# A change to a kernel

A Trainium2 kernel in raw Bass. Each change is traced through the code before it is run; then its result is given, and at the end why.

## The inputs

From the reference program:

~~~python
D_MODEL = 2048
BATCH = 1
SEQ = 512
DEPTH = 1
DEC_BATCH = 8
DEC_SEQ = 1
PAST_LEN = 256
PAGE_SIZE = 128
HEAD_DIM = 64
N_HEADS = 16
D_ATTN = N_HEADS * HEAD_DIM
D_CONV = D_MODEL - D_ATTN
CONV_W = 3
DIL_STEPS = 128
DILATIONS = (1, 4, 16)
WINDOWS = tuple(DIL_STEPS * d for d in DILATIONS)
W_MAX = max(WINDOWS)
N_BUCKETS = 32
MAX_EXACT = N_BUCKETS // 2
MAX_DIST = W_MAX
D_FF = ((8 * D_MODEL + 2) // 3 + 255) // 256 * 256
D_PLE = 256
EPS = 1e-6
SPLITS = [D_ATTN, 2 * D_ATTN, 3 * D_ATTN, 3 * D_ATTN + D_CONV, 3 * D_ATTN + 2 * D_CONV]
D_IN = 3 * D_ATTN + 3 * D_CONV
kernel_name = "hymba_dilated_swa_shortconv_step"
_drawn_inputs = setup_inputs
def setup_inputs(seed: int = 0) -> dict:
    key = jax.random.key(seed)
    ks = jax.random.split(key, 24)
    f32 = jnp.float32
    nrm = lambda k, shape, s=1.0: jax.random.normal(k, shape, f32) * s
    gain = lambda k, shape: 1.0 + 0.05 * jax.random.normal(k, shape, f32)
    L_buf = min(W_MAX, PAST_LEN)
    return {
        "x_prompt": nrm(ks[0], (BATCH, SEQ, D_MODEL)),
        "x_sample": nrm(ks[1], (DEC_BATCH, DEC_SEQ, D_MODEL)),
        "p_prompt": nrm(ks[2], (DEPTH, BATCH, SEQ, D_PLE)),
        "p_sample": nrm(ks[3], (DEPTH, DEC_BATCH, DEC_SEQ, D_PLE)),
        "cache_k": nrm(ks[4], (DEPTH, DEC_BATCH, L_buf, N_HEADS, HEAD_DIM)),
        "cache_v": nrm(ks[5], (DEPTH, DEC_BATCH, L_buf, N_HEADS, HEAD_DIM)),
        "state_conv": nrm(ks[6], (DEPTH, DEC_BATCH, CONV_W - 1, D_CONV)),
        "rel_bias": nrm(ks[7], (N_BUCKETS, N_HEADS), 0.5),
        "g_mix": gain(ks[8], (DEPTH, D_MODEL)),
        "w_in": nrm(ks[9], (DEPTH, D_MODEL, D_IN), D_MODEL ** -0.5),
        "q_norm": gain(ks[10], (DEPTH, HEAD_DIM)),
        "k_norm": gain(ks[11], (DEPTH, HEAD_DIM)),
        "conv_w": nrm(ks[12], (DEPTH, CONV_W, D_CONV), CONV_W ** -0.5),
        "g_attn_out": gain(ks[13], (DEPTH, D_ATTN)),
        "g_conv_out": gain(ks[14], (DEPTH, D_CONV)),
        "w_out": nrm(ks[15], (DEPTH, D_ATTN + D_CONV, D_MODEL), (D_ATTN + D_CONV) ** -0.5),
        "g_ffn": gain(ks[16], (DEPTH, D_MODEL)),
        "w_gate": nrm(ks[17], (DEPTH, D_MODEL, D_FF), D_MODEL ** -0.5),
        "w_up": nrm(ks[18], (DEPTH, D_MODEL, D_FF), D_MODEL ** -0.5),
        "w_down": nrm(ks[19], (DEPTH, D_FF, D_MODEL), D_FF ** -0.5),
        "g_ple": gain(ks[20], (DEPTH, D_MODEL)),
        "w_ple_gate": nrm(ks[21], (DEPTH, D_MODEL, D_MODEL), D_MODEL ** -0.5),
        "w_ple_proj": nrm(ks[22], (DEPTH, D_PLE, D_MODEL), D_PLE ** -0.5),
    }
def setup_inputs(seed=0):
    import zlib
    import numpy as np
    out = dict(_drawn_inputs(seed))
    spreads = {}
    factors = {'g_ple': 21.502}
    for name, (base, spread) in spreads.items():
        noise = np.random.default_rng([zlib.crc32(name.encode()), seed]).standard_normal(out[name].shape)
        drawn = base * np.exp(spread * noise) if base else spread * noise
        out[name] = __import__('jax').numpy.asarray(drawn.astype(out[name].dtype))
    for name, factor in factors.items():
        out[name] = (out[name] * factor).astype(out[name].dtype)
    return out
~~~

## The kernel

This version passes the check below. Parts that the changes do not touch are left out, as marked.

~~~python
from contextlib import ExitStack
import numpy as np
import concourse.bass as bass
from concourse import mybir
F32 = mybir.dt.float32
F32R = mybir.dt.float32r
ALU = mybir.AluOpType
ACT = mybir.ActivationFunctionType
X = mybir.AxisListType.X
P = 128
D_MODEL, SEQ, DEC, PAST = 2048, 512, 8, 256
HEADS, HD = 16, 64
# ... lines 13 to 19 left out
T = SEQ + DEC
HALF = T // 2
KT = D_MODEL // P
KA = D_ATTN // P
KC = D_CONV // P
QB = SEQ // P
KU = 8
UNIT = KU * P
RAW, HILO = 2, 4
KP2 = KT // 2
EARLY = KP2 // 2
FT = D_FF // P
PAIRS = FT
TURN = 4
DOWN = ((4,), (7, 7), (8, 7), (6, 5))
CHUNKS = len(DOWN)
KCACHE = PAST // P
# ... lines 37 to 40 left out
KINDS = (V_, K_, Q_, H_, C_, B_)
PAIR_UNITS = 2 * len(KINDS)
U_CONV = KA * PAIR_UNITS
U_ATTN = U_CONV + KT
U_G = U_ATTN + KT
G_UNITS = 7 * PAIRS
U_D = U_G + G_UNITS
# ... lines 48 to 52 left out
T_CONV = KA * len(KINDS)
T_ATTN = T_CONV + KT
T_D = T_ATTN + KT
# ... lines 56 to 61 left out
SQ_X = 0
SQ_CONV = SQ_X + 2 * (KC + KA - 1)
SQ_ATTN = SQ_X + 2 * (KC + KA)
SQ_FFN = SQ_ATTN
SQ_PLE = SQ_FFN + 2 * KT
N_X, N_CONV, N_ATTN, N_FFN, N_PLE = range(1, 6)
CONSTANTS = 13
# ... lines 69 to 75 stand in the diff
def bucket_table():
    dist = SEQ - 1 - np.arange(BIAS_W)
    n = np.maximum(dist, 1)
# ... lines 79 to 81 left out
    count = sum(((dist >= 0) & (dist % d == 0) & (dist <= d * DIL_STEPS)).astype(int) for d in DILATIONS)
# ... lines 83 to 90 left out
class Span:
    def __init__(self, first, per=0, turn=0):
        assert first % HILO == 0 and per % HILO == 0
        self.first, self.per, self.turn = first, per, turn
    def count(self, u):
        return self.turn * self.per + (self.first + u + 1)
    def landed(self, u):
        first = self.first - G_UNITS if self.first >= U_D else self.first
        return self.turn * (16 * self.per // RAW) + 16 * ((first + u) // RAW + 1)
def build(nc, cache_k, cache_v, state_conv, rel_bias, w_in, w_out, w_down, w_ple_gate, w_gate, w_up,
# ... lines 101 to 108 left out
    def sem(name):
        return ctx.enter_context(nc.semaphore(name))
# ... lines 111 to 118 left out
    rstd = sb("rstd", [P, T])
    gsq = sb("gsq", [P, T])
# ... lines 121 to 131 left out
    hid = sb("hid", [P, KT, T], scope=lower)
# ... lines 133 to 139 left out
    v_t = sb("v_t", [P, T], scope=mix)
    k_t = sb("k_t", [P, T], scope=mix)
    q_t = sb("q_t", [P, T], scope=mix)
# ... lines 143 to 194 left out
    after = ExitStack()
# ... lines 196 to 200 left out
    def halves(tile):
        return tile.rearrange("p (h t) -> p h t", h=2)
# ... lines 203 to 234 left out
    aux = ctx.enter_context(nc.psum_tensor("aux", [P, 4, 512], F32))
    BANK_S, BANK_D, BANK_T, BANK_O = range(4)
    def bank(at):
# ... lines 238 to 248 stand in the diff
    s_whi = sem("weights_hi_written")
    s_wlo = sem("weights_split")
    s_unit = sem("unit_multiplied")
    s_read = sem("product_read")
    s_x = sem("operand_tile_split")
    s_xhi = sem("operand_hi_written")
    l_table, l_state = sem("table_landed"), sem("state_landed")
# ... lines 256 to 262 stand in the diff
    s_qk, s_cols = sem("qk_normed"), sem("sample_cols")
    s_qkhi, s_khi2, s_qk2 = sem("qk_hi"), sem("k_hi_doubled"), sem("qk_split")
    s_nat, s_vhi, s_v2 = sem("v_transposed"), sem("v_hi"), sem("v_split")
    s_u, s_tap, s_conv = sem("u_ready"), sem("conv_tap"), sem("conv_ready")
    s_ident, s_sqs, s_zero, s_pad = (sem("identity_cleared"), sem("squares_step"), sem("squares_cleared"),
# ... lines 268 to 281 left out
    s_xspread = sem("first_rstd_transposed")
    s_xwide = sem("first_rstd_spread")
    s_wv = sem("cached_values_times_prob")
    s_nsum, s_nroot, s_ninv = sem("norm_summed"), sem("norm_root"), sem("norm_rstd")
    l_res = [sem(f"residual_landed{i}") for i in range(2)]
    s_h = sem("h_tile_summed")
    s_hsq, s_hsum = sem("h_tile_squared"), sem("h_squares_added")
    s_sig, s_f, s_fhi = sem("sigmoid"), sem("hidden_step"), sem("hidden_hi")
# ... lines 290 to 296 stand in the diff
    s_hi_a, s_hi_b = sem("late_hi_even_top"), sem("late_hi_odd")
    s_lo_a, s_lo_b = sem("late_split_even_top"), sem("late_split_odd")
    s_b12, s_parts, s_xphi, s_xp = (sem("half_scaled"), sem("parts_added"), sem("parts_hi"), sem("parts_split"))
    s_sum, s_cp, s_ev, s_c11, s_sc = (sem("blocks_added"), sem("products_copied"), sem("products_combined"),
# ... lines 301 to 310 left out
    def _(sp):
        def load(at, u, w, k0, nk, tile, width=P):
            if not (at.first + u < RAW):
                sp.wait_ge(s_wlo, at.count(u) - RAW)
                sp.sem_inc(s_freed, 1)
            sp.dma_start(wraw[:, u % RAW, 0:nk * width],
                         w[bass.ds(tile, 1), :, k0 * width:(k0 + nk) * width].squeeze(0)).then_inc(landed[u % RAW], 16)
        def load_x(g):
            sp.dma_start(hid[:, g * XP:(g + 1) * XP, :], x_tiles[:, g * XP:(g + 1) * XP, :]).then_inc(l_x[g], 16)
        def pair(at, j, first=False):
# ... lines 321 to 332 stand in the diff
        for part, m0 in enumerate((KT // 2, 0)):
            with sp.Fori(0, 2) as i:
                at = Span(U_CONV + part * KT // 2, 4, i)
                for b in range(4):
                    load(at, b, w_out, KA, KC, i * 4 + (m0 + b))
        with sp.Fori(0, KT // 4) as i:
# ... lines 339 to 341 left out
        def block(to, w, row, parity, tile, landed_at):
            sp.dma_start(to, w[bass.ds(tile + row, 1), :, parity * UNIT:(parity + 1) * UNIT].squeeze(0)
                         ).then_inc(landed_at, 16)
        def block_pair(i, first=False, last=False):
            for e, w in enumerate((w_gate, w_up)):
                if not (first and e == 0):
                    sp.wait_ge(s_sum, i * 8 + 4 * e)
                    sp.sem_inc(s_freed, 1)
# ... lines 350 to 356 left out
                if not (first and e == 0):
                    sp.wait_ge(s_wlo, i * 14 + (U_G + 7 * e - 7 + 5))
                    sp.sem_inc(s_freed, 1)
# ... lines 360 to 363 left out
        sp.wait_ge(s_o, 2 * KA)
        sp.wait_ge(s_out, 4 * KA)
        block_pair(0, first=True)
        with sp.Fori(1, PAIRS // 2 - 1) as i:
            block_pair(i)
# ... lines 369 to 375 stand in the diff
        sp.wait_ge(d_flo[0], 16)
        sp.wait_ge(d_flo[1], 16)
        for u in range(2):
            load(Span(U_D), u, w_down, 0, DOWN[0][0], u)
        for n in range(DOWN[0][0]):
            load_hidden(0, n)
        for m in range(2, KT):
            load(Span(U_D), m, w_down, 0, DOWN[0][0], m)
            if m == 4:
                sp.wait_ge(s_unit, U_D)
# ... lines 386 to 404 stand in the diff
        for i in range(KT // PT):
            load(Span(U_PLE), i, w_ple_proj, 0, KP, i, PT * P)
        with sp.Fori(0, KT // 2) as i:
# ... lines 408 to 411 left out
        sp.wait_ge(s_y, KT * 2)
        sp.dma_start(y_tiles[:, KT - 1, :], hid[:, KT - 1, :]).then_inc(d_last, 16)
    @block.tensor
    def _(pe):
        mm = nc.tensor.matmul
        def unit(at, u, operand, tiles, slot, first, last, ready=None, between=None, n0=0, signal=True, to=None):
            pe.wait_ge(s_wlo, at.count(u))
            to = acc_of(slot) if to is None else to
# ... lines 420 to 448 left out
        def attention(a, g, final=False):
# ... lines 450 to 517 left out
        def heads(j, a, g):
            if g == 8:
# ... lines 520 to 522 left out
                else:
                    pe.wait_ge(s_xwide, 1)
# ... lines 525 to 528 left out
                pe.wait_ge(s_sq, 2 * j + 2)
                spread_sum(headsum, sq).then_inc(s_ssq, 1)
            if g == 10:
# ... lines 532 to 538 stand in the diff
                done.then_inc(s_nat, 1)
            if g == 11 and a is not None:
                pe.wait_ge(s_out, 4 * a + 2)
        def pair(at, j, a):
            for g in range(PAIR_UNITS):
                n = g // 2
                if g % 2 == 0 and (a is not None or n >= 2):
# ... lines 546 to 556 stand in the diff
                                            ident[:, :])
                    nc.tensor.transpose(aux[:, BANK_D, 0:DEC], gsq[0:DEC, QB:QB + 1].broadcast_to([DEC, P]),
                                        ident[0:DEC, 0:DEC]).then_inc(s_xspread, 1)
                if a is not None:
                    attention(a, g)
# ... lines 562 to 564 left out
        for h in range(2):
            done = mm(aux[0:HEADS, BANK_S + h, 0:BIAS_W // 2], rel[:, :],
# ... lines 567 to 572 left out
        for i in range(2):
            pe.wait_ge(s_read, T_CONV + i - 1)
            unit(at, i, mixed, range(KC - 1), i, True, False, (s_x, KT + 1) if i == 0 else None, signal=False)
        unit(at, 0, mixed, (KC - 1,), 0, False, True, (s_x, KT + KC), n0=KC - 1)
        pe.wait_ge(s_sqs, SQ_CONV)
# ... lines 578 to 581 left out
        pe.wait_ge(s_ninv, N_CONV)
        pe.wait_ge(s_biased, 8 * (KA - 1))
        for b in range(QB):
            nc.tensor.transpose(aux[:, BANK_S, b * P:(b + 1) * P], gsq[:, b:b + 1].broadcast_to([P, P]), ident[:, :])
        nc.tensor.transpose(aux[:, BANK_D, 0:DEC], gsq[0:DEC, QB:QB + 1].broadcast_to([DEC, P]),
                            ident[0:DEC, 0:DEC]).then_inc(s_wide, 1)
        for i in range(2, KT):
            if i == 2:
                pe.wait_ge(s_v2, KA)
                pe.wait_ge(s_o, 2 * (KA - 1))
                unit(at, i, mixed, range(KC), None, True, True, to=spare)
                pe.wait_ge(s_wide, 2)
# ... lines 594 to 604 stand in the diff
            at = Span(U_ATTN, 4, i)
            for b in range(4):
                pe.wait_ge(s_read, i * 4 + (T_ATTN + b - 1))
                unit(at, b, mixed, range(KC, KT), b % 2, True, True, (s_x, KT + KC + 1) if b == 0 else None)
        def triple(to, w, u, p):
# ... lines 610 to 613 left out
            mm(to, w_h, hi, start=p == 0, stop=False)
            mm(to, w_h, lo, start=False, stop=False)
# ... lines 616 to 620 left out
        def first_products(at):
            for u in range(4):
                pe.wait_ge(s_wlo, at.count(u))
                if u in (0, 3):
                    pe.wait_ge(s_read, T_D - 1 + u // 3)
# ... lines 626 to 645 left out
        def gate_up(at, it, r, fresh=False):
# ... lines 647 to 649 left out
            for u in range(4 if first else 0, 7):
# ... lines 651 to 654 left out
                if u == 1:
                    pe.wait_ge(s_ev, it * 24 + (6 * r - 2))
                if u == 2:
                    pe.wait_ge(s_cp, it * 8 + (2 * r + 1))
                if u == 3:
                    pe.wait_ge(s_ev, it * 24 + 6 * r)
                if u == 5:
                    pe.wait_ge(s_ev, it * 24 + (6 * r + 1))
                if u == 6:
                    pe.wait_ge(s_ev, it * 24 + (6 * r + 2))
# ... lines 665 to 670 left out
        with pe.Fori(1, PAIRS // TURN) as it:
            for r in range(TURN):
                gate_up(Span(U_G, 7 * TURN, it), it, r)
# ... lines 674 to 699 stand in the diff
        for i in range(KT // PT):
            pe.wait_ge(s_wlo, at.count(i))
            for n in range(PT):
# ... lines 703 to 705 left out
                pe.wait_ge(s_read, T_PLE + m - 1)
                for kt in range(KP):
                    at_n = slice((kt * PT + n) * P, (kt * PT + n + 1) * P)
                    for h in range(2):
                        done = products(acc[:, m % 2, h, 0:HALF], whi[:, i % HILO, at_n], wlo[:, i % HILO, at_n],
# ... lines 711 to 715 left out
        pe.wait_ge(s_sqs, SQ_PLE)
        spread_sum(ones, acc_h).then_inc(s_nsum, 1)
        def gate(i):
            at = Span(U_GATE, 4, i)
            for b in range(2):
                pe.wait_ge(s_read, i * 2 + (T_GATE + b - 1))
# ... lines 722 to 726 left out
    def _(act):
        on = nc.scalar.activation
        def split(at, u, width=UNIT):
            act.wait_ge(landed[u % RAW], at.landed(u))
            if not (at.first + u < HILO):
                act.wait_ge(s_unit, at.count(u) - HILO)
            on(whi[:, u % HILO, 0:width], wraw[:, u % RAW, 0:width], ACT.Copy).then_inc(s_whi, 1)
        def root_of(tile, width):
            return on(halves(tile[:, :]), aux_sum, ACT.Sqrt, bias=EPS, scale=1.0 / width)
        def attention(a, g):
            if 1 <= g <= 8:
                c = g - 1
                w = (c % QB + 1) * P
                act.wait_ge(s_pt, 8 * a + (c + 1))
                if c >= 2:
                    act.wait_ge(s_pv, 4 * a + c // 2)
                on(pthi[:, 0:c % QB + 1, c % 2, :], aux[:, BANK_T, 0:w].rearrange("p (k f) -> p k f", f=P), ACT.Copy
                   ).then_inc(s_pthi, 1)
            if g <= 7:
                w = (g % QB + 1) * P
                act.wait_ge(s_nmax, 8 * a + (g + 1))
                on(prob[:, g % 2, 0:w], prob[:, g % 2, 0:w], ACT.Exp, bias=stats[:, 0:1],
                   accum_out=stats[:, 1:2]).then_inc(s_exp, 1)
            if g == 5:
                act.wait_ge(s_row, 5 * a + 2)
                on(row[:, :], row[:, :], ACT.Exp, bias=row_stats[:, 0:1], accum_out=row_stats[:, 1:2]
                   ).then_inc(s_sexp, 1)
        def q_hi(j):
            act.wait_ge(s_qk, 2 * j + 2)
            on(q_both[0][0:HD, :], q_t[0:HD, 0:SEQ], ACT.Copy)
            on(q_both[1][HD:P, :], q_t[HD:P, 0:SEQ], ACT.Copy).then_inc(s_qkhi, 1)
        def heads(j, a, g, last):
            if g == 7:
                if a is not None:
# ... lines 761 to 767 stand in the diff
                if a is not None:
                    act.wait_ge(s_qk, 2 * j)
                root_of(qk_rstd, HD).then_inc(s_root, 1)
                act.wait_ge(s_read, 6 * j + 3)
                on(sq[:, :], q_t[:, :], ACT.Square).then_inc(s_sq, 1)
                act.wait_ge(s_qk, 2 * j + 1)
                if a is not None:
# ... lines 775 to 786 left out
            if g == 10:
                act.wait_ge(s_nat, j + 1)
                if a is not None:
                    act.wait_ge(s_pv, 4 * a + 4)
                    act.wait_ge(s_v2, j)
                on(vhi[:, :, :], aux[:, BANK_T, :].rearrange("p (b f) -> p b f", b=QB), ACT.Copy).then_inc(s_vhi, 1)
                if not last:
                    q_hi(j)
# ... lines 795 to 804 stand in the diff
                       ).then_inc(s_nroot, 1)
                if a is not None:
                    attention(a, g)
# ... lines 808 to 813 left out
        def conv_hi(c):
            operand_hi(c, hid[:, KA + c, :], ROWS["conv"] + c).then_inc(s_xhi, 1)
# ... lines 816 to 822 stand in the diff
        for t in range(KT):
            if t % XP == 0:
                act.wait_ge(l_x[t // XP], 16)
            operand_hi(t, hid[:, t, :], ROWS["mix"] + t).then_inc(s_xhi, 1)
            if t == 4:
                act.wait_ge(s_table, 1)
                on(bias_sb.rearrange("h (a w) -> h a w", a=2), aux[0:HEADS, BANK_S:BANK_D + 1, 0:BIAS_W // 2], ACT.Copy
                   ).then_inc(s_bias, 1)
            if t in START_SPLITS:
                split(FIRST, START_SPLITS.index(t))
        split(FIRST, 2)
        split(FIRST, 3)
        def square_x(t):
            if t > 2:
                act.wait_ge(s_xadd, t - 2)
            on(x_sum if t == 0 else tmp[:, t % 2, :], hid[:, t, :], ACT.Square).then_inc(s_xsq, 1)
# ... lines 839 to 841 left out
        pair(Span((KA - 1) * PAIR_UNITS), KA - 1, KA - 2, last=True)
# ... lines 843 to 845 left out
        for i in range(KT):
            if i == 0:
                act.wait_ge(s_nsum, N_CONV)
                on(gsq[:, 0:QB], aux[:, BANK_D, 0:QB], ACT.Sqrt, bias=EPS, scale=1.0 / D_CONV)
                on(gsq[0:DEC, QB:QB + 1], aux[0:DEC, BANK_D, QB:QB + 1], ACT.Sqrt, bias=EPS, scale=1.0 / D_CONV
                   ).then_inc(s_nroot, 1)
# ... lines 852 to 866 stand in the diff
            w = 7 * r + v
            nn = it * 4 + r
            if v == 0:
                act.wait_ge(l_11, nn * 16 + 16)
                source = block_11
            elif v == 2:
                act.wait_ge(l_12, nn * 16 + 16)
                source = block_12
            elif v == 4:
                act.wait_ge(l_22[r % 2], it * 32 + (r // 2 * 16 + 16))
                source = block_22(r)
            else:
                act.wait_ge(s_sum, it * 16 + (4 * r + {1: 2, 3: 1, 5: 4, 6: 3}[v]))
                source = sum_2 if v in (1, 6) else sum_1
            act.wait_ge(s_unit, at.count(w) - HILO)
            on(whi[:, w % HILO, :], source, ACT.Copy).then_inc(s_whi, 1)
        def half_scaled(p):
# ... lines 884 to 887 left out
            on(b12[:, p % 2, :], hid[:, 2 * p, HALF:T], ACT.Copy, scale=cols[:, g0:g0 + 1]).then_inc(s_b12, 1)
# ... lines 889 to 899 left out
        def square_h(i):
# ... lines 901 to 903 left out
            on(acc_h if i == 0 else gsq[:, :], hid[:, i, :], ACT.Square).then_inc(s_hsq, 1)
# ... lines 905 to 931 left out
        def gate_up(at, it, r, fresh=False, last=False):
# ... lines 933 to 935 left out
            for u in range(7):
# ... lines 937 to 943 left out
                if u == 2:
                    if r % 2 == 0:
                        if not fresh:
                            act.wait_ge(d_flo[r // 2], it * 16)
                        to = gate_set[:, 0, 0:HALF]
                    else:
                        if not (fresh and r == 1):
                            act.wait_ge(s_f, i * 3 - 1)
                        to = up_t[:, 0, 0:HALF]
                    on(to, first_to(2) if first else bank(Z_), ACT.Copy).then_inc(s_cp, 1)
# ... lines 954 to 961 left out
                if first and u == 4:
                    act.wait_ge(s_nsum, N_FFN)
                    root_of(rstd, D_MODEL).then_inc(s_nroot, 1)
                if r % 2 == 1 and u == 0:
# ... lines 966 to 968 left out
                    else:
                        act.wait_ge(s_f, i * 3)
                        act.wait_ge(d_fhi, i * 16)
                    on(sig_t[:, :, :], gate_set, ACT.Sigmoid).then_inc(s_sig, 1)
                if r % 2 == 0 and u == 1 and not first:
                    hidden_hi(it * 2 + r // 2 - 1, tmp[:, (r // 2 + 1) % 2 * 2:(r // 2 + 1) % 2 * 2 + 2, :])
        def hidden_hi(i, source):
            act.wait_ge(s_f, i * 3 + 2)
            on(sig_t[:, :, :].bitcast(F32R), source, ACT.Copy).then_inc(s_fhi, 1)
        for r in range(TURN):
            gate_up(Span(U_G), 0, r, fresh=True)
        with act.Fori(1, PAIRS // TURN - 1) as it:
            for r in range(TURN):
                gate_up(Span(U_G, 7 * TURN, it), it, r)
        it = PAIRS // TURN - 1
# ... lines 984 to 994 stand in the diff
        act.wait_ge(s_f, PAIRS // 2 * 3)
        for b in range(4):
            first_copy(KT // 4 - 1, b)
            split(Span(U_CHUNK[1] - 4), HILO + b)
        for c in range(1, CHUNKS):
            if c == CHUNKS - 1:
                act.wait_ge(l_p, 16)
                act.wait_ge(s_unit, U_CHUNK[c])
                for t in range(KP):
                    on(p_slot(t)[:, 0, :], p_t[:, t, :], ACT.Copy).then_inc(s_phi, 1)
            with act.Fori(0, KT // 2) as i:
# ... lines 1006 to 1008 left out
                for b in range(2):
                    split(at, HILO + 2 + b)
                    if c == CHUNKS - 1:
                        m = i * 2 + b
                        act.wait_ge(s_read, i * 2 + (T_PLE - KT + b + 1))
# ... lines 1014 to 1018 left out
        root_of(rstd, D_MODEL).then_inc(s_nroot, 1)
        def gate(i, last_turn=False):
            at = Span(U_GATE, 4, i)
            for b in range(2):
                if not last_turn:
                    split(at, HILO + 2 * b)
                act.wait_ge(s_read, i * 2 + (T_GATE + b + 1))
                on(act_t[:, :], res[:, 0, :], ACT.Sigmoid).then_inc(s_sig, 1)
# ... lines 1027 to 1032 left out
    def _(dve):
        V = nc.vector
        def split(at, u, width=UNIT):
            dve.wait_ge(s_whi, at.count(u))
            V.tensor_tensor(wlo[:, u % HILO, 0:width], wraw[:, u % RAW, 0:width],
                            whi[:, u % HILO, 0:width].bitcast(F32), ALU.subtract).then_inc(s_wlo, 1)
        def scaled(out, slot, by, source=None):
            return V.tensor_tensor(halves(out), acc_of(slot) if source is None else source, halves(by[:, :]), ALU.mult)
# ... lines 1041 to 1043 left out
        def attention(a, g, final=False):
# ... lines 1045 to 1104 left out
            if g == 7:
# ... lines 1106 to 1109 left out
                for t in range(KCACHE):
                    V.tensor_tensor(cached(t), cached(t), p_cols[:, t, :].rearrange("p (b e) -> p b e", b=DEC)
                                    .unsqueeze(3).broadcast_to([P, DEC, 2, HD]), ALU.mult).then_inc(s_wv, 1)
                dve.wait_ge(s_wv, 3 * a + 2)
                V.tensor_tensor(cached(0), cached(0), cached(1), ALU.add).then_inc(s_wv, 1)
            if g == 8:
                V.tensor_tensor(out_s[:, :, :], qkv_s[:, 2, :].unsqueeze(2).broadcast_to([P, DEC, 2]),
                                p_cols[:, KCACHE, :].rearrange("p (b e) -> p b e", b=DEC), ALU.mult).then_inc(s_out, 1)
            if g == 10:
# ... lines 1119 to 1122 left out
                V.tensor_tensor(out_s[:, :, :], out_s[:, :, :],
                                aux[:, BANK_D, 0:DEC].unsqueeze(2).broadcast_to([P, DEC, 2]), ALU.add).then_inc(s_out, 1)
                dve.wait_ge(s_out, 4 * a + 2)
                for e in range(2):
                    V.tensor_copy(hid[e * HD:(e + 1) * HD, a, SEQ:T], out_s[e * HD:(e + 1) * HD, :, e]).then_inc(s_out, 1)
        def cached(t):
            return kv.rearrange("p (b t) (e d) -> p t b e d", t=KCACHE, e=2)[:, t, :, :, :]
        def keys_times_q(e):
            part = kv.rearrange("p (b t) f -> p b t f", t=KCACHE)[:, 4 * e:4 * e + 4, :, :]
            return V.tensor_tensor(part, part, aux[:, BANK_D, :].rearrange("p (b f) -> p b f", b=4)
                                   .unsqueeze(2).broadcast_to([P, 4, KCACHE, P]), ALU.mult)
        def norm_q(j, a):
            norm_head(q_t, ROWS["q"], 2 * j + 1)
            V.tensor_copy(qkv_s[:, 0, :], q_t[:, SEQ:T]).then_inc(s_cols, 1)
            if a is not None:
                dve.wait_ge(s_out, 4 * a + 1)
            V.tensor_copy(qkv_s[:, 2, :], v_t[:, SEQ:T]).then_inc(s_cols, 1)
        def q_lo(j):
            dve.wait_ge(s_qkhi, 2 * j + 2)
            for e in range(2):
                rows, others = slice(e * HD, (e + 1) * HD), slice((1 - e) * HD, (2 - e) * HD)
                done = V.tensor_tensor(q_both[e][others, :], q_t[rows, 0:SEQ], q_both[e][rows, :].bitcast(F32),
                                       ALU.subtract)
            done.then_inc(s_qk2, 1)
        def v_lo(j):
            dve.wait_ge(s_vhi, j + 1)
# ... lines 1149 to 1170 stand in the diff
            if g == 1:
                dve.wait_ge(s_unit, 12 * j + 2)
                if a is None:
                    V.tensor_copy(halves(v_t[:, :]), acc_of(0)).then_inc(s_read, 1)
                else:
                    dve.wait_ge(d_v, 16 * j)
                    scaled(v_t[:, :], 0, rstd).then_inc(s_read, 1)
            if g == 3:
                dve.wait_ge(s_unit, 12 * j + 4)
                if a is None:
                    V.tensor_copy(halves(k_t[:, :]), acc_of(1)).then_inc(s_read, 1)
                else:
                    dve.wait_ge(d_k, 16 * j)
# ... lines 1184 to 1196 stand in the diff
                    dve.wait_ge(s_conv, j)
                scaled(conv[:, :], 1, rstd).then_inc(s_read, 1)
            if g == 9:
                dve.wait_ge(s_unit, 12 * j + 10)
                scaled(gate_t[:, :], 0, rstd).then_inc(s_read, 1)
                dve.wait_ge(s_read, 6 * j + 5)
                if a is not None:
                    dve.wait_ge(d_u, 16 * j)
                V.tensor_tensor(u_t[:, 2:2 + T], conv[:, :], gate_t[:, :], ALU.mult).then_inc(s_u, 1)
                if not last:
                    norm_q(j, a)
            if g == 8:
                norm_head(k_t, ROWS["k"], 2 * j)
                V.tensor_copy(qkv_s[:, 1, :], k_t[:, SEQ:T]).then_inc(s_cols, 1)
# ... lines 1211 to 1221 left out
            if g == 11:
                dve.wait_ge(s_unit, 12 * j + 12)
                scaled(gate_t[:, :], 1, rstd).then_inc(s_read, 1)
# ... lines 1225 to 1227 left out
                dve.wait_ge(s_read, 6 * j + 6)
                dve.wait_ge(s_tap, 5 * j + 5)
                V.tensor_tensor(hid[:, j + KA, :], conv[:, :], gate_t[:, :], ALU.mult).then_inc(s_conv, 1)
# ... lines 1231 to 1264 left out
        def conv_lo(c):
            dve.wait_ge(s_xhi, KT + c + 1)
            operand_lo(c, hid[:, KA + c, :], ROWS["conv"] + c).then_inc(s_x, 1)
# ... lines 1268 to 1275 left out
        for t in range(KT):
            dve.wait_ge(s_xhi, t + 1)
            operand_lo(t, hid[:, t, :], ROWS["mix"] + t).then_inc(s_x, 1)
# ... lines 1279 to 1290 left out
        for i in range(KT):
            m = (KA + i) % KT
            if i == 0:
                dve.wait_ge(s_nroot, N_CONV)
                V.reciprocal(gsq[:, 0:QB], gsq[:, 0:QB])
                V.reciprocal(gsq[0:DEC, QB:QB + 1], gsq[0:DEC, QB:QB + 1]).then_inc(s_ninv, 1)
                dve.wait_ge(s_wide, 1)
                V.tensor_copy(rstd[:, 0:SEQ], aux[:, BANK_S, :])
                V.tensor_copy(rstd[:, SEQ:T], aux[:, BANK_D, 0:DEC]).then_inc(s_wide, 1)
                dve.wait_ge(s_wide, 2)
            else:
                split(at, i + HILO)
            dve.wait_ge(s_unit, U_CONV + i + 1)
            if i > 0:
                dve.wait_ge(s_h, i)
            scaled(act_t[:, :], i % 2, rstd, spare if i == 2 else None).then_inc(s_read, 1)
            dve.wait_ge(s_read, T_CONV + i + 1)
            dve.wait_ge(l_res[i % 2], 16 * (i // 2 + 1))
            V.tensor_tensor(hid[:, m, :], act_t[:, :], res[:, i % 2, :], ALU.add).then_inc(s_h, 1)
            if i == 0:
                split(at, HILO)
# ... lines 1312 to 1320 stand in the diff
            if i == KT - 1:
                dve.wait_ge(s_nroot, N_ATTN)
                V.reciprocal(rstd_attn[:, :], rstd_attn[:, :]).then_inc(s_ninv, 1)
# ... lines 1324 to 1344 left out
        def block_lo(at, r, v):
            w = 7 * r + v
            source = (block_11, sum_2, block_12, sum_1, block_22(r), sum_1, sum_2)[v]
# ... lines 1348 to 1359 left out
        def parts_added(p):
# ... lines 1361 to 1366 left out
            to, half, g1_minus = sums_of(p), b12[:, p % 2, :], odd_minus[:, p:p + 1]
# ... lines 1368 to 1584 left out
    def _(pool):
# ... lines 1586 to 1605 left out
        def attention(a, fresh=False):
            load_values(a)
            if fresh:
                store_skew(8, 10)
                store_skew(10, 12)
            pool.wait_ge(s_row, 5 * a + 1)
            apart()
            load_bias(a + 1)
            if fresh:
                store_skew(12, 14)
            pool.wait_ge(s_spv, a + 1)
            apart()
            load_keys(a + 1)
            if fresh:
                store_skew(14, 16)
            pool.wait_ge(s_biased, 8 * a + 8)
            apart()
            if fresh:
                pool.wait_ge(d_skew, 16 * 4)
            load_skew(a + 1)
            pool.wait_ge(s_o, 2 * a + 2)
            pool.wait_ge(s_out, 4 * a + 4)
            add_squares(acc_attn, hid[:, a, :], 4 * a + (SQ_X + 2))
        def store_rows(j):
            pool.wait_ge(s_read, 6 * j + 1)
            apart()
            pool.dma_start(v_tiles[:, bass.ds(j, 1), :].squeeze(1), v_t[:, :]).then_inc(d_v, 16)
            pool.wait_ge(s_qk, 2 * j + 1)
            apart()
            pool.dma_start(k_tiles[:, bass.ds(j, 1), :].squeeze(1), k_t[:, :]).then_inc(d_k, 16)
            pool.wait_ge(s_u, j + 1)
            apart()
            pool.dma_start(u_tail[:, bass.ds(j, 1), :].squeeze(1), u_t[:, SEQ:T + 2]).then_inc(d_u, 16)
# ... lines 1639 to 1662 left out
        pool.wait_ge(s_xspread, 1)
        for n in range(1, 4):
# ... lines 1665 to 1671 stand in the diff
        def pair(a, fresh=False):
            attention(a, fresh)
            store_rows(a + 1)
            pool.wait_ge(s_conv, a + 2)
            add_squares(acc_conv, hid[:, a + (KA + 1), :], 4 * a + (SQ_X + 4))
        pair(0, fresh=True)
        pool.wait_ge(d_skew2, 64)
        with pool.Fori(1, KA - 1) as a:
            pair(a)
        for i in range(KT):
            if i < 2:
                pool.wait_ge(s_conv, KC)
            else:
                pool.wait_ge(s_h, i - 1)
# ... lines 1686 to 1692 stand in the diff
        pool.wait_ge(d_v, 16 * KA)
        pool.wait_ge(d_k, 16 * KA)
        pool.wait_ge(d_u, 16 * KA)
        for m in range(KT):
            pool.wait_ge(s_h, m + (KT + 1))
            if m % 4 == 3:
                pool.dma_start(h_dram[:, m - 3:m + 1, :], hid[:, m - 3:m + 1, :]).then_inc(d_h[m // 4], 16)
        def store_hidden(i, s):
            pool.wait_ge(s_f, i * 3 + 3)
            apart()
            pool.dma_start(f_dram[:, bass.ds(i * 2, 2), 0, :], sig_t[:, :, :]).then_inc(d_fhi, 16)
            pool.dma_start(f_dram[:, bass.ds(i * 2, 2), 1, :], tmp[:, 2 * s:2 * s + 2, :]
                           ).then_inc(d_flo[s], 16)
# ... lines 1706 to 1722 left out
        pool.wait_ge(d_flo[0], 16 * (PAIRS // 4))
# ... lines 1724 to 1729 left out
        pool.wait_ge(d_flo[1], 16 * (PAIRS // 4))
# ... lines 1731 to 1787 left out
~~~

## The check

Each version is built for the chip and then run in the instruction-level simulator with its race detector on. The run must end, and the outputs must be finite and agree with the reference within bounds. A version can fail by a data race, a semaphore race, a deadlock, NaN or inf, wrong values, a read of memory that it has not written, or a refusal by the build. The simulator fills memory that was never written with NaN and refuses most reads of bytes that still belong to an earlier tile.

## Change 1, to the kernel above

~~~diff
--- before.py
+++ after.py
@@ -69,7 +69,7 @@
 PIECES = 8
 XP = KT // PIECES
 START_SPLITS = (1, 8)
-X_SQUARES = (range(0, 5), range(5, 10), range(10, KT))
+X_SQUARES = (range(0, 4), range(4, 8), range(8, 12), range(12, KT))
 X_OF = (0, 3, 1, 4, 5, 6, 2)
 Z_, X_, Y_, W_ = (0, 0), (0, 1), (1, 0), (1, 1)
 BANK_OF = (Z_, X_, Z_, Y_, W_, X_, Y_)
@@ -238,11 +238,13 @@
         return acc[:, at[0], at[1], 0:HALF]
     def pair_of(tile):
         return tile.rearrange("p n (h t) -> p n h t", h=2)
+    def first_down(m):
+        return (spare, spare_low, acc_of(0), acc_of(1))[m]
     def first_to(u):
         return aux[:, BANK_T, 0:HALF] if u == 2 else bank(BANK_OF[u])
     def acc_of(slot):
         return acc[:, slot, :, 0:HALF]
-    spare = aux[:, BANK_T:BANK_O + 1, 0:HALF]
+    spare, spare_low = aux[:, BANK_T:BANK_O + 1, 0:HALF], aux[:, BANK_S:BANK_D + 1, 0:HALF]
     aux_sum = (aux.rearrange("p b f -> p (b f)")[:, 0:2 * (1024 - HALF)]
                .rearrange("p (h t) -> p h t", h=2)[:, :, 0:HALF])
     landed = [sem(f"unit_landed{i}") for i in range(RAW)]
@@ -256,7 +258,7 @@
     l_x = [sem(f"x_tiles_landed{g}") for g in range(PIECES)]
     l_gains = sem("gains_landed")
     s_const, s_table, s_bias = sem("constants"), sem("bias_gathered"), sem("bias_rows")
-    s_xsq, s_xadd, s_vk = sem("x_squared"), sem("x_squares_added"), sem("first_vk_scaled")
+    s_xsq, s_xadd, s_vkq = sem("x_squared"), sem("x_squares_added"), sem("first_vkq_scaled")
     d_bias, d_skew, d_rows = sem("bias_stored"), sem("skew_stored"), sem("row_bias_stored")
     d_state = sem("old_state_passed_on")
     s_sq, s_ssq, s_root, s_inv = sem("squared"), sem("heads_summed"), sem("root_ready"), sem("inverse_ready")
@@ -290,7 +292,7 @@
     d_h = [sem(f"h_stored{g}") for g in range(4)]
     d_fhi, d_flo = sem("hidden_hi_stored"), [sem(f"hidden_lo_stored{i}") for i in range(2)]
     l_f0 = [sem(f"first_hidden_landed{n}") for n in range(DOWN[0][0])]
-    l_f = [sem(f"hidden_landed{c}") for c in range(CHUNKS)]
+    l_f = [[sem(f"hidden_landed{c}_{part}") for part in range(len(DOWN[c]))] for c in range(CHUNKS)]
     l_11, l_21, l_12 = sem("block11_landed"), sem("block21_landed"), sem("block12_landed")
     l_22 = [sem(f"block22_landed{i}") for i in range(2)]
     s_minus = sem("odd_columns_negated")
@@ -321,12 +323,12 @@
             for n, kind in enumerate(KINDS):
                 load(at, 2 * n, w_in, 0, KU, j + kind // P)
                 if first and n == 0:
-                    load_x(1)
-                    load_x(3)
+                    load_x(2)
                 load(at, 2 * n + 1, w_in, KU, KU, j + kind // P)
                 if first and n == 0:
-                    load_x(5)
-                    load_x(7)
+                    load_x(4)
+                    load_x(6)
+        load_x(0)
         pair(FIRST, 0, first=True)
         with sp.Fori(0, KA - 1) as a:
             pair(Span(PAIR_UNITS, PAIR_UNITS, a), a + 1)
@@ -369,7 +371,7 @@
         block_pair(PAIRS // 2 - 1, last=True)
         def load_hidden(c, n):
             sp.dma_start(f_slot(c, n).bitcast(F32), f_dram[:, F_CHUNK[c] + n, :, :]
-                         ).then_inc(l_f[c] if c else l_f0[n], 16)
+                         ).then_inc(l_f[c][n // DOWN[c][0]] if c else l_f0[n], 16)
         sp.wait_ge(s_wlo, U_D)
         sp.wait_ge(s_sum, 4 * PAIRS)
         sp.wait_ge(d_fhi, 16 * 2)
@@ -386,19 +388,20 @@
                 sp.wait_ge(s_ev, 6 * PAIRS)
                 sp.wait_ge(d_flo[0], 16 * 5)
                 sp.wait_ge(d_flo[1], 16 * 4)
-            for n in {4: (0,), 5: (1,), 6: (2,), 7: (3, 4), 8: (5,), 9: (6,), 10: (7,), 11: (8, 9)}.get(
-                    m, (m - 2,) if m > 11 else ()):
-                if n == 7:
-                    sp.wait_ge(d_fhi, 16 * (PAIRS // 2))
-                load_hidden(1, n)
-        sp.wait_ge(d_flo[0], 16 * (PAIRS // 4))
-        sp.wait_ge(d_flo[1], 16 * (PAIRS // 4))
+            if m >= 5:
+                load_hidden(1, m - 5)
+            if m == 12:
+                sp.wait_ge(d_fhi, 16 * (PAIRS // 2))
+                sp.wait_ge(d_flo[0], 16 * (PAIRS // 4))
+                sp.wait_ge(d_flo[1], 16 * (PAIRS // 4))
         for c in range(1, CHUNKS):
             after = sum(DOWN[c + 1]) if c + 1 < CHUNKS else 0
             for i in range(KT // 2):
                 at = Span(U_CHUNK[c] + 4 * i)
                 for b in range(4):
                     part = b // 2
+                    if c == 1 and i == 0 and b > 0:
+                        load_hidden(1, 10 + b)
                     load(at, b, w_down, F_CHUNK[c] + part * DOWN[c][0], DOWN[c][part], 2 * i + b % 2)
                     if b % 2 == 1 and 2 * i + part - 1 in range(after):
                         load_hidden(c + 1, 2 * i + part - 1)
@@ -532,7 +535,7 @@
                 if a is not None:
                     pe.wait_ge(s_pt2, 8 * a + 8)
                 else:
-                    pe.wait_ge(s_vk, 2)
+                    pe.wait_ge(s_vkq, 3)
                 pe.wait_ge(s_read, 6 * j + 3)
                 for b in range(QB):
                     done = nc.tensor.transpose(aux[:, BANK_T, b * P:(b + 1) * P], v_t[:, b * P:(b + 1) * P], ident[:, :])
@@ -546,11 +549,11 @@
                     pe.wait_ge(s_read, 6 * j + (n - 1))
                 unit(at, g, mixed, range(g % 2 * KU, (g % 2 + 1) * KU), n % 2, g % 2 == 0, g % 2 == 1,
                      (s_x, g * KU + 1) if a is None and g < 2 else None)
-                if a is None and g == 2:
+                if a is None and g == 5:
                     pe.wait_ge(s_bias, 1)
                     pe.wait_ge(s_xadd, KT - 1)
                     column_sums(x_sum).then_inc(s_nsum, 1)
-                if a is None and g == 4:
+                if a is None and g == 6:
                     pe.wait_ge(s_ninv, N_X)
                     for b in range(QB):
                         nc.tensor.transpose(aux[:, BANK_S, b * P:(b + 1) * P], gsq[:, b:b + 1].broadcast_to([P, P]),
@@ -594,11 +597,9 @@
             else:
                 pe.wait_ge(s_read, T_CONV + i - 1)
                 unit(at, i, mixed, range(KC), i % 2, True, True)
-            if i == 3:
-                pe.wait_ge(s_read, T_CONV + 3)
-            if 2 <= i <= PAIR_UNITS + 1:
-                attention(KA - 1, i - 2, final=True)
-            if i == 14:
+            if 3 <= i <= PAIR_UNITS + 2:
+                attention(KA - 1, i - 3, final=True)
+            if i == KT - 1:
                 pe.wait_ge(s_sqs, SQ_ATTN)
                 spread_sum(ones, acc_attn).then_inc(s_nsum, 1)
         with pe.Fori(0, 4) as i:
@@ -674,26 +675,25 @@
         def down_units(c, part):
             n0 = sum(DOWN[c][:part])
             return lambda n: f_slot(c, n), range(n0, n0 + DOWN[c][part])
+        pe.wait_ge(s_nroot, N_FFN)
         for b in range(4):
-            if b < 2:
-                pe.wait_ge(s_ev, 6 * PAIRS - 2 * (1 - b))
-            if b == 0:
+            if b >= 2:
                 pe.wait_ge(s_cp, 2 * PAIRS)
-            else:
-                pe.wait_ge(s_read, T_D + b - 1)
+                pe.wait_ge(s_ev, 6 * PAIRS)
             unit(Span(U_D), b, *down_units(0, 0), b % 2, True, True,
-                 between=(lambda n: pe.wait_ge(l_f0[n], 16)) if b == 0 else None)
+                 between=(lambda n: pe.wait_ge(l_f0[n], 16)) if b == 0 else None, to=first_down(b))
         with pe.Fori(1, KT // 4) as i:
             for b in range(4):
                 pe.wait_ge(s_read, i * 4 + (T_D + b - 1))
                 unit(Span(U_D, 4, i), b, *down_units(0, 0), b % 2, True, True)
         for c in range(1, CHUNKS):
-            pe.wait_ge(l_f[c], 16 * sum(DOWN[c]))
             with pe.Fori(0, KT // 2) as i:
                 at = Span(U_CHUNK[c], 4, i)
+                pe.wait_ge(l_f[c][0], 16 * DOWN[c][0])
                 for b in range(2):
                     pe.wait_ge(s_read, i * 2 + (T_D + c * KT + b - 1))
                     unit(at, b, *down_units(c, 0), b, True, False)
+                pe.wait_ge(l_f[c][1], 16 * DOWN[c][1])
                 for b in range(2):
                     unit(at, 2 + b, *down_units(c, 1), b, False, True)
         at = Span(U_PLE)
@@ -761,7 +761,7 @@
                     act.wait_ge(s_ssq, 2 * j)
                 act.wait_ge(s_read, 6 * j + 3)
                 if a is None:
-                    act.wait_ge(s_vk, 2)
+                    act.wait_ge(s_vkq, 3)
                 on(sq[:, :], k_t[:, :], ACT.Square).then_inc(s_sq, 1)
             if g == 8:
                 act.wait_ge(s_ssq, 2 * j + 1)
@@ -795,10 +795,10 @@
         def pair(at, j, a, last=False):
             for g in range(PAIR_UNITS):
                 split(at, g + HILO)
-                if a is None and g < 3:
+                if a is None and g < 4:
                     for t in X_SQUARES[g]:
                         square_x(t)
-                if a is None and g == 3:
+                if a is None and g == 5:
                     act.wait_ge(s_nsum, N_X)
                     on(gsq[:, 0:QB], aux[:, BANK_D, 0:QB], ACT.Sqrt, bias=EPS, scale=1.0 / D_MODEL)
                     on(gsq[0:DEC, QB:QB + 1], aux[0:DEC, BANK_D, QB:QB + 1], ACT.Sqrt, bias=EPS, scale=1.0 / D_MODEL
@@ -816,7 +816,7 @@
         def operand_hi(m, source, gain):
             return on(mixed(m)[:, 0, :], source, ACT.Copy, scale=cols[:, gain:gain + 1])
         act.dma_start(cols[:, :], gains).then_inc(l_gains, 16)
-        for g in range(0, PIECES, 2):
+        for g in range(1, PIECES, 2):
             act.dma_start(hid[:, g * XP:(g + 1) * XP, :], x_tiles[:, g * XP:(g + 1) * XP, :]).then_inc(l_x[g], 16)
         act.dma_start(state_t[:, :, :], old_state).then_inc(l_state, 16)
         act.wait_ge(l_gains, 16)
@@ -852,15 +852,15 @@
             split(at, i + HILO)
             if i == 1:
                 q_hi(KA - 1)
-            if 2 <= i <= PAIR_UNITS + 1:
-                attention(KA - 1, i - 2)
+            if 3 <= i <= PAIR_UNITS + 2:
+                attention(KA - 1, i - 3)
             if i < KA - 1:
                 operand_hi(KC + i, hid[:, i, :], ROWS["attn"] + i).then_inc(s_xhi, 1)
-            if i == 12:
+            if i == 13:
                 act.wait_ge(s_o, 2 * KA)
                 act.wait_ge(s_out, 4 * KA)
                 operand_hi(KT - 1, hid[:, KA - 1, :], ROWS["attn"] + KA - 1).then_inc(s_xhi, 1)
-            if i == 14:
+            if i == KT - 1:
                 act.wait_ge(s_nsum, N_ATTN)
                 root_of(rstd_attn, D_ATTN).then_inc(s_nroot, 1)
         def block_hi(at, it, r, v):
@@ -984,11 +984,14 @@
         for r in range(TURN):
             gate_up(Span(U_G + 7 * TURN * it), it, r, last=r == TURN - 1)
         hidden_hi(PAIRS // 2 - 1, tmp[:, 2:4, :])
-        def first_copy(i, b):
+        def first_copy(i, b, source=None):
             m = i * 4 + b
             act.wait_ge(s_unit, m + (U_D + 1))
-            on(halves(hid[:, m, :]), acc_of(b % 2), ACT.Copy).then_inc(s_read, 1)
-        with act.Fori(0, KT // 4 - 1) as i:
+            on(halves(hid[:, m, :]), acc_of(b % 2) if source is None else source, ACT.Copy).then_inc(s_read, 1)
+        for b in range(4):
+            first_copy(0, b, first_down(b))
+            split(Span(U_D), HILO + b, DOWN[0][0] * P)
+        with act.Fori(1, KT // 4 - 1) as i:
             for b in range(4):
                 first_copy(i, b)
                 split(Span(U_D, 4, i), HILO + b, DOWN[0][0] * P)
@@ -1149,22 +1152,13 @@
             V.tensor_tensor(vlo[:, :, :], aux[:, BANK_T, :].rearrange("p (b f) -> p b f", b=QB),
                             vhi[:, :, :].bitcast(F32), ALU.subtract).then_inc(s_v2, 1)
         def heads(j, a, g, last):
-            if a is None and g < 3:
+            if a is None and g < 4:
                 for t in X_SQUARES[g]:
                     if t > 0:
                         dve.wait_ge(s_xsq, t + 1)
                         if t > 1:
                             dve.wait_ge(s_xadd, t - 1)
                         V.tensor_tensor(x_sum, x_sum, tmp[:, t % 2, :], ALU.add).then_inc(s_xadd, 1)
-            if a is None and g == 3:
-                dve.wait_ge(s_nroot, N_X)
-                V.reciprocal(gsq[:, 0:QB], gsq[:, 0:QB])
-                V.reciprocal(gsq[0:DEC, QB:QB + 1], gsq[0:DEC, QB:QB + 1]).then_inc(s_ninv, 1)
-            if a is None and g == 4:
-                dve.wait_ge(s_xspread, 1)
-                V.tensor_copy(rstd[:, 0:SEQ], aux[:, BANK_S, :])
-                V.tensor_copy(rstd[:, SEQ:T], aux[:, BANK_D, 0:DEC]).then_inc(s_xwide, 1)
-                dve.wait_ge(s_xwide, 1)
             if a is None and g == 5:
                 dve.wait_ge(d_bias, 16)
                 V.memset(u_t[:, 0:2], 0.0).then_inc(s_pad, 1)
@@ -1184,13 +1178,22 @@
                     scaled(k_t[:, :], 1, rstd).then_inc(s_read, 1)
             if g == 5:
                 dve.wait_ge(s_unit, 12 * j + 6)
-                if a is not None:
+                if a is None:
+                    V.tensor_copy(halves(q_t[:, :]), acc_of(0)).then_inc(s_read, 1)
+                    dve.wait_ge(s_nroot, N_X)
+                    V.reciprocal(gsq[:, 0:QB], gsq[:, 0:QB])
+                    V.reciprocal(gsq[0:DEC, QB:QB + 1], gsq[0:DEC, QB:QB + 1]).then_inc(s_ninv, 1)
+                else:
                     dve.wait_ge(s_qkhi, 2 * j)
-                scaled(q_t[:, :], 0, rstd).then_inc(s_read, 1)
-                if a is None:
-                    dve.wait_ge(s_read, 2)
-                    for tile in (v_t, k_t):
-                        V.tensor_tensor(tile[:, :], tile[:, :], rstd[:, :], ALU.mult).then_inc(s_vk, 1)
+                    scaled(q_t[:, :], 0, rstd).then_inc(s_read, 1)
+            if a is None and g == 6:
+                dve.wait_ge(s_xspread, 1)
+                V.tensor_copy(rstd[:, 0:SEQ], aux[:, BANK_S, :])
+                V.tensor_copy(rstd[:, SEQ:T], aux[:, BANK_D, 0:DEC]).then_inc(s_xwide, 1)
+                dve.wait_ge(s_xwide, 1)
+                dve.wait_ge(s_read, 3)
+                for tile in (k_t, q_t, v_t):
+                    V.tensor_tensor(tile[:, :], tile[:, :], rstd[:, :], ALU.mult).then_inc(s_vkq, 1)
             if g == 7:
                 dve.wait_ge(s_unit, 12 * j + 8)
                 if a is not None:
@@ -1312,9 +1315,9 @@
                 norm_q(KA - 1, KA - 2)
             if i == 1:
                 q_lo(KA - 1)
-            if 2 <= i <= PAIR_UNITS + 1:
-                attention(KA - 1, i - 2, final=True)
-            if i < KA - 1 or i == 12:
+            if 3 <= i <= PAIR_UNITS + 2:
+                attention(KA - 1, i - 3, final=True)
+            if i < KA - 1 or i == 13:
                 t = min(i, KA - 1)
                 dve.wait_ge(s_xhi, KT + KC + t + 1)
                 operand_lo(KC + t, hid[:, t, :], ROWS["attn"] + t).then_inc(s_x, 1)
@@ -1665,7 +1668,7 @@
             pool.wait_ge(s_unit, 4 + n)
             store_skew(2 * n, 2 * n + 2)
         pool.dma_start(old_passed, state_conv[0, :, 1, :]).then_inc(d_state, 16)
-        pool.wait_ge(s_vk, 2)
+        pool.wait_ge(s_vkq, 3)
         store_rows(0)
         pool.wait_ge(s_conv, 1)
         add_squares(acc_conv, hid[:, KA, :], SQ_X)
@@ -1686,7 +1689,7 @@
             pool.dma_start(res[:, i % 2, :], x_tiles[:, (KA + i) % KT, :]).then_inc(l_res[i % 2], 16)
             if i == 6:
                 load_values(KA - 1)
-            if i == 12:
+            if i == KT - 1:
                 pool.wait_ge(s_o, 2 * KA)
                 pool.wait_ge(s_out, 4 * KA)
                 add_squares(acc_attn, hid[:, KA - 1, :], SQ_CONV)
~~~

### Trace

1. Diff hunks, in order.
   - `X_SQUARES`: four groups of four, run at g = 0..3.
   - `first_down`, `spare_low`: the first four down products go to aux banks T/O, S/D, then acc slots 0 and 1.
   - `s_vk` becomes `s_vkq` (count 3). `l_f` is split per part.
   - SP: x pieces 0, 2, 4, 6 come from SP and the odd ones from ACT. The `load_hidden(1, n)` schedule and the `d_fhi`/`d_flo` waits move.
   - PE: column sums at g == 5, spread at g == 6. Last attention moves to i = 3..14, and the attention norm sum to i == 15. The down start changes.
   - ACT: same shifts, `operand_hi(KT - 1)` at i == 13, the root at i == 15, an unrolled `first_copy(0, b, ...)`.
   - DVE: raw copy of q, scaling of k, q, v at g == 6, attention shift, operand at i == 13.
   - Pool: wait on `s_vkq`; last `add_squares(acc_attn, ...)` moves from i == 12 to i == 15.

2. x loads. SP issues 0, then 2, 4, 6; ACT runs `range(1, PIECES, 2)`, giving 1, 3, 5, 7. All eight are covered once, each on its own `l_x[g]`. Closed.

3. Squares. ACT covers t = 0..15 over g = 0..3 and DVE reaches `s_xadd` 15 in g = 3. PE waits for `KT - 1` = 15 at g = 5. ACT at g = 5 splits unit 9 (needs `s_unit` 6, given by PE before its sum) and then waits for `s_nsum`. No cycle appears. The declaration of `x_sum` is left out, so an alias with a tile written at g = 3 or 5 cannot be judged.

4. Are k, q and v used before scaling? DVE at g = 5 waits for `s_unit` 6, copies q, then waits for `s_nroot`. PE at g = 6 runs its unit, waits for `s_ninv`, and transposes into banks S and D. DVE at g = 6 waits for `s_xspread`, copies rstd, waits for `s_xwide`, and issues three multiplies. ACT at g = 7 waits for `s_vkq` 3 before squaring k, PE at g = 10 waits for 3, and Pool waits for 3 before `store_rows(0)`. Each reader is behind all three.

5. Spare banks and attention. DVE reads the i = 2 conv product in T/O and raises `s_read` to T_CONV + 3. The explicit wait at i == 3 is gone. Attention g = 1 now runs at i = 4, after `pe.wait_ge(s_read, T_CONV + i - 1)`, which is T_CONV + 3. Attention g = 0 previously ran at i = 2 without that wait; its body is left out, so its banks cannot be checked. The g = 1 use is closed by the wait at i = 4.

6. End of the conv loop, with KT = 16, KA = D_ATTN / P = 8. Attention g = 11 falls at i = 14. ACT and DVE split the last attention operand at i = 13, after g = 10, when `s_out` can reach 4 * KA. PE at i = 15 runs `unit(at, 15, ...)` and then waits for `s_sqs` SQ_ATTN. That depends on Pool at i = 15, which waits only for `s_h` 14, so this is no deadlock.

7. Who else touches the tile that Pool squares? Pool at i == 15 executes `add_squares(acc_attn, hid[:, KA - 1, :], SQ_CONV)`, reading hid tile 7. DVE in its conv loop uses `m = (KA + i) % KT`; at i = 15, m = 23 % 16 = 7. So `V.tensor_tensor(hid[:, m, :], act_t[:, :], res[:, i % 2, :], ALU.add)` writes hid tile 7. Does a wait put the write after Pool's read?
   - `split(at, i + HILO)` waits for `s_whi`. ACT performs this split before its i == 15 `act.wait_ge(s_nsum, N_ATTN)`, so it carries no news of the sum.
   - `dve.wait_ge(s_unit, U_CONV + 16)`: PE signals unit 15 before `pe.wait_ge(s_sqs, SQ_ATTN)`.
   - `dve.wait_ge(s_h, 15)` and `s_read` are DVE's own.
   - `dve.wait_ge(l_res[1], 16 * 8)`: Pool issues the residual DMA for i = 15 before reaching `add_squares`.
   - `s_nroot` N_ATTN is waited for later in the same trip, after the add.

   None covers Pool's read.

8. How was it ordered before? Pool squared tile 7 at i == 12 and PE waited for SQ_ATTN at i == 14, before unit 15. DVE's wait for unit 15 at i = 15 therefore followed the squares. With PE's wait moved behind unit 15, that edge is lost. The Trainium skill's architecture page says the engines run in parallel and synchronize only through semaphores. If DVE is first, the sum takes squares of h instead of attention output.

9. Is the overlap realistic? Pool waits for `s_h` 14 (DVE trip 13), issues one DMA, and then starts its squares. DVE can write tile 7 once that DMA lands and unit 15 is finished. There is no ordering in either direction.

10. Down start. PE b = 0 and 1 write T/O and S/D. S/D held the FFN sum, whose ACT read precedes `s_nroot` 4; T's `first_to(2)` read was followed by PE waits on `s_cp`. b = 2 and 3 write acc after `s_cp` 88 and `s_ev` 264. m = 4 waits for T_D + 3, covering m = 2. ACT copies from the same four places. `first_copy` overwriting hid follows `hidden_hi`, which waits for `s_f`. Nothing fails in the printed lines.

11. Hidden loads. m = 5..15 gives n = 0..10, and b = 1..3 gives 11..13: fourteen in all. Parts are 7/7, 8/7 and 6/5, matching `n // DOWN[c][0]` and the waits. Tiles up to n = 7 are F tile 11, pair 5. Pair 8's store behind `d_flo[0]` 80 needs sigmoid 8, which ACT gates with `d_fhi` 128. Later n follow the full waits at m == 12. The stores those waits need do not depend on load 12 or later, so no deadlock follows.

12. Weighing. The scaling, bank and hidden-load changes close on printed waits. The one open fault is step 7: Pool's read of `hid[:, 7, :]` and DVE's residual add into it at i = 15 have no edge between them. The build should accept the kernel, and a race detector should report this pair. The forecast is a data race between Pool and DVE.

Verdict before the run: it fails with a data race (chance of passing: 6 in 100).

### Result

The version failed with a data race.

~~~text
RaceCondition: Single-core race (core 0)
WRITE(hid) without proper synchronization with prior op READ(hid) which is Pool instruction #124, but this WRITE is only synchronized with Pool instructions through #106.
Prior Instruction I-10888 :  PL TensorTensor wait:S[squares_step]>=30 out=[dt.float32@gsq_set:[[520, 128], [1, 520]]] in=[dt.float32@hid_set+3640:[[8320, 128], [1, 520]], dt.float32@hid_set+3640:[[8320, 128], [1, 520]]] op=AluOpType.mult  update:S[squares_step]++1
Current Instruction I-9141 : DVE TensorTensor wait:S[residual_landed1]>=128 out=[dt.float32@hid_set+3640:[[8320, 128], [1, 520]]] in=[dt.float32@tmp_set+1040:[[2080, 128], [1, 520]], dt.float32@tmp_set+520:[[2080, 128], [1, 520]]] op=AluOpType.add  update:S[h_tile_summed]++1
~~~

## Trying a fix

Step 7 found this. Offset 3640 is 7 * 520, `hid` tile 7: Pool's #124 is the squares multiply waiting for 30, and DVE's residual add waits only for `residual_landed1` 128. DVE must wait for `SQ_ATTN`, 32, which keeps PE's later sum.

~~~diff
--- before.py
+++ after.py
@@ -1309,4 +1309,6 @@
             scaled(act_t[:, :], i % 2, rstd, spare if i == 2 else None).then_inc(s_read, 1)
             dve.wait_ge(s_read, T_CONV + i + 1)
+            if i == KT - 1:
+                dve.wait_ge(s_sqs, SQ_ATTN)
             dve.wait_ge(l_res[i % 2], 16 * (i // 2 + 1))
             V.tensor_tensor(hid[:, m, :], act_t[:, :], res[:, i % 2, :], ALU.add).then_inc(s_h, 1)
~~~

The new wait puts DVE's write of tile 7 after both Pool steps. Pool needs only `s_h` 14, `s_o` 16 and `s_out` 32, which DVE's trips up to i = 14 and PE's attention supply, so no cycle should form. The count 32 is the one PE already waits for. The main risk is a second fault in the attention shift or in the down start, where left-out bodies decide; success is likelier than not. Chance of passing: 82 in 100.

The patched version passed the check.

The run confirms that the race is gone and no deadlock follows; nothing was run on a chip. The patch cures the fault but over-orders: "must wait for `SQ_ATTN`, 32" is false, since the reading multiply raises 30 to 31, and a wait for 31 would cover that read. The second count is likely the accumulation, in left-out lines. "waits only" omits DVE's `s_unit`, `s_h` and `s_read` waits; "needs only" omits Pool's wait for 30. DVE's add can no longer overlap that last step.

## Why change 1 failed

The deciding rule is the Trainium skill's architecture page: engines run in parallel and synchronize only through semaphores. Before the change Pool squared at i == 12 and PE waited for `SQ_ATTN` at i == 14, so DVE's wait for unit 15 carried the order. On a chip. If DVE's write came first, the attention norm would sum squares of the wrong data (not run).

The trace in hindsight. The forecast was right. Step 7 decided it, with tile 7 and each DVE wait tested; step 8 named the lost edge through unit 15. One side remark is false. Step 6 says "Pool at i = 15, which waits only for `s_h` 14", but the same block also has `pool.wait_ge(s_o, 2 * KA)` and `pool.wait_ge(s_out, 4 * KA)`, that is 16 and 32. Its conclusion of no deadlock survives, since final attention ends at i = 14. Step 9 leaves out the same two waits between the DMA and the squares; neither orders the read against DVE's write. Steps 3 and 5 left the alias of `x_sum` and the banks of attention g = 0 open on left-out lines. The patched version keeps both, so the check found no fault there; it settles nothing about the chip.

To carry over. When a wait is moved behind an engine's signalling instruction, list every other engine that took its order from that signal. Then test, for each of them, whether another chain of waits still orders its accesses against the work that the moved wait covered.
